# A change to a kernel

A Trainium2 kernel in Tile. Each change is traced through the code before it is run; then its result is given, and at the end why.

## The inputs

From the reference program:

~~~python
D_MODEL = 1024
BATCH = 1
SEQ = 512
DEPTH = 2
N_MIXERS = 2
CHUNK = 64
A_HEADS = 8
A_DK = 128
A_DV = 128
A_CONV = 5
A_W = A_HEADS * A_DK
A_VW = A_HEADS * A_DV
A_CONV_CH = 2 * A_W + A_VW
A_IN = 2 * A_W + 2 * A_VW + 4 * A_HEADS
B_HEADS = 4
B_DK = 128
B_DV = 256
B_RANK = 16
B_TAU = 16.0
B_KW = B_HEADS * B_DK
B_VW = B_HEADS * B_DV
B_IN = 2 * B_KW + 2 * B_VW + 2 * B_RANK
D_FF = 4 * D_MODEL
DEEPNORM_ALPHA = (2 * DEPTH) ** 0.25
DEEPNORM_BETA = (8 * DEPTH) ** -0.25
LN_EPS = 1e-5
RMS_EPS = 1e-6
N_A_LAYERS = (DEPTH + 1) // 2
N_B_LAYERS = DEPTH // 2
kernel_name = "hybrid_gdn_gla_deepnorm_encoder"
F32 = jnp.float32
_drawn_inputs = setup_inputs
def setup_inputs(seed: int = 0) -> dict:
    key = jax.random.key(seed)
    ks = jax.random.split(key, 20)
    nrm = jax.random.normal
    x = nrm(ks[0], (BATCH, SEQ, D_MODEL), F32)
    a_w_in = nrm(ks[1], (N_A_LAYERS, D_MODEL, A_IN), F32) * D_MODEL ** -0.5
    a_conv = nrm(ks[2], (N_A_LAYERS, A_CONV, A_CONV_CH), F32) * A_CONV ** -0.5
    a_alog = jnp.log(jax.random.uniform(ks[3], (N_A_LAYERS, 2, A_HEADS), F32, 1.0, 16.0))
    dt = jnp.exp(jax.random.uniform(ks[4], (N_A_LAYERS, 2, A_HEADS), F32, math.log(1e-3), math.log(1e-1)))
    a_dt_bias = dt + jnp.log(-jnp.expm1(-dt))
    a_norm_g = 1.0 + 0.02 * nrm(ks[5], (N_A_LAYERS, A_DV), F32)
    a_w_out = nrm(ks[6], (N_A_LAYERS, A_VW, D_MODEL), F32) * (A_VW ** -0.5 * DEEPNORM_BETA)
    b_w_in = nrm(ks[7], (N_B_LAYERS, D_MODEL, B_IN), F32) * D_MODEL ** -0.5
    b_gate_w2 = nrm(ks[8], (N_B_LAYERS, 2, B_RANK, B_KW), F32) * B_RANK ** -0.5
    b_gate_b = 0.1 * nrm(ks[9], (N_B_LAYERS, 2, B_KW), F32)
    b_norm_g = 1.0 + 0.02 * nrm(ks[10], (N_B_LAYERS, B_DV), F32)
    b_w_out = nrm(ks[11], (N_B_LAYERS, B_VW, D_MODEL), F32) * (B_VW ** -0.5 * DEEPNORM_BETA)
    ln1_g = 1.0 + 0.02 * nrm(ks[12], (DEPTH, D_MODEL), F32)
    ln1_b = 0.02 * nrm(ks[13], (DEPTH, D_MODEL), F32)
    mlp_w1 = nrm(ks[14], (DEPTH, D_MODEL, D_FF), F32) * D_MODEL ** -0.5
    mlp_w2 = nrm(ks[15], (DEPTH, D_FF, D_MODEL), F32) * (D_FF ** -0.5 * DEEPNORM_BETA)
    ln2_g = 1.0 + 0.02 * nrm(ks[16], (DEPTH, D_MODEL), F32)
    ln2_b = 0.02 * nrm(ks[17], (DEPTH, D_MODEL), F32)
    return {"x": x, "a_w_in": a_w_in, "a_conv": a_conv, "a_alog": a_alog, "a_dt_bias": a_dt_bias,
            "a_norm_g": a_norm_g, "a_w_out": a_w_out, "b_w_in": b_w_in, "b_gate_w2": b_gate_w2,
            "b_gate_b": b_gate_b, "b_norm_g": b_norm_g, "b_w_out": b_w_out, "ln1_g": ln1_g,
            "ln1_b": ln1_b, "mlp_w1": mlp_w1, "mlp_w2": mlp_w2, "ln2_g": ln2_g, "ln2_b": ln2_b}
def setup_inputs(seed=0):
    import zlib
    import numpy as np
    out = dict(_drawn_inputs(seed))
    spreads = {}
    factors = {'a_norm_g': 8.0, 'b_gate_b': 6.308, 'b_norm_g': 8.0}
    for name, (base, spread) in spreads.items():
        noise = np.random.default_rng([zlib.crc32(name.encode()), seed]).standard_normal(out[name].shape)
        drawn = base * np.exp(spread * noise) if base else spread * noise
        out[name] = __import__('jax').numpy.asarray(drawn.astype(out[name].dtype))
    for name, factor in factors.items():
        out[name] = (out[name] * factor).astype(out[name].dtype)
    return out
~~~

## The kernel

This version passes the check below. Parts that the changes do not touch are left out, as marked.

~~~python
import contextlib
import math
import numpy as np
import concourse.bass as bass
from concourse import mybir
from concourse.masks import make_identity
F32 = mybir.dt.float32
F32R = mybir.dt.float32r
BF16 = mybir.dt.bfloat16
F16 = mybir.dt.float16
AF = mybir.ActivationFunctionType
ALU = mybir.AluOpType
AX = mybir.AxisListType
PSUM = bass.MemoryType.PSUM
P = 128
S = 512
D = 1024
KT = D // P
NT = S // P
# ... lines 20 to 23 left out
class Ctx:
    def __init__(self, tc, nc, pools):
        self.tc, self.nc = tc, nc
        self.const, self.big, self.wst, self.whl, self.small = pools
        nc_ = nc
        self.ident = self.const.tile([P, P], F32, name="ident")
        make_identity(nc_, self.ident[:, :])
        self.xth = self.xtl = self.xt = None
        self.cols = None
        self.dma_i = 0
        nc.scalar.preload_act_table_set("natural_log_exp_and_others")
    def dma(self, out, in_):
        self.dma_i += 1
        eng = self.nc.sync
        eng.dma_start(out, in_)
    def exp_ln_after(self, ins):
        with self.tc.issue_after(ins.ins):
            self.nc.scalar.preload_act_table_set("natural_log_exp_and_others")
# ... lines 42 to 47 left out
    def in_order(self, engine):
        traced = self.nc.cur_bb.bb.instructions
        last = traced[-1]
        yield
        start = next(k for k in reversed(range(len(traced))) if traced[k] is last) + 1
        prev = None
        for i in list(traced[start:]):
            if i.engine == engine:
                if prev is not None:
# ... lines 57 to 61 left out
    def banks(self, **bufs):
        with contextlib.ExitStack() as es:
            self.psum = {tag: es.enter_context(self.tc.tile_pool(name="ps" + tag, bufs=n, space=PSUM))
                         for tag, n in bufs.items()}
            yield
    def bank(self, shape, dt, name, tag):
        return self.psum[tag].tile(list(shape), dt, name=name, tag=tag)
    def split(self, src, shape, pool=None):
        nc = self.nc
        if pool is None:
            hi = self.whl.tile(shape, F32R, name="wh", tag="wh")
            lo = self.whl.tile(shape, F32R, name="wl", tag="wl")
        else:
            pool, hi, lo, bufs = pool
            hi = pool.tile(shape, F32R, name=hi, tag=hi, bufs=bufs)
            lo = pool.tile(shape, F32R, name=lo, tag=lo, bufs=bufs)
# ... lines 78 to 87 stand in the diff
        return self.split(st, [P, 2, 512], pool)
    def mm3(self, ps, ah, al, bh, bl, start, stop, stick=False, **kw):
        mm = self.nc.tensor.matmul
        mm(ps, ah, bh, start=start, stop=False, **kw)
        with self.tc.high_priority() if stick else contextlib.nullcontext():
            mm(ps, ah, bl, start=False, stop=False, **kw)
            mm(ps, al, bh, start=False, stop=stop, **kw)
    def stack(self, src, times):
        nc = self.nc
        n = src.shape[-1]
        both = self.whl.tile([P, KT, n * (times + 1)], F32R, name="ws", tag="wh")
        hi = both[:, :, :n * times]
        if times > 1:
            nc.scalar.copy(hi.rearrange("p k (i n) -> p k i n", n=n), src.unsqueeze(2).to_broadcast([P, KT, times, n]))
        else:
            nc.scalar.copy(hi, src)
        self.low = nc.vector.tensor_tensor(both[:, :, n * times:], src, both[:, :, :n].bitcast(F32), ALU.subtract)
        return both, n * times
    def stacked(self, ps, w, n, xh, xl, start, stop):
        mm = self.nc.tensor.matmul
        mm(ps[:w.shape[-1]], w, xh, start=start, stop=stop, skip_group_check=True)
        mm(ps[:n], w[:, :n], xl, start=False, stop=stop, skip_group_check=True)
    def proj_cm(self, w, c0, tag, n=P, name="pj", parts=None):
        wh, wl = parts or self.wcols(w, c0, n)
        ps = self.bank([P, S], F32, name=name, tag=tag)
        for k in range(KT):
            self.mm3(ps[:n, :], wh[:, k, :], wl[:, k, :], self.xth[:, k, :], self.xtl[:, k, :],
                     k == 0, k == KT - 1)
        return ps
    def proj_halves(self, specs, between=None):
        between = between or {}
        out = [self.bank([P, S], F32, name=name, tag=tag) for _, name, tag in specs]
        for hf in range(2):
            sl = slice(hf * 256, hf * 256 + 256)
# ... lines 122 to 131 left out
    def new_x(self):
        self.xth = self.big.tile([P, KT, S], F32R, name="xth", tag="xth")
        self.xtl = self.big.tile([P, KT, S], F32R, name="xtl", tag="xtl")
    def xpose(self, t, src, tags=("tp",), qs=(0, 1), warm=None):
        nc = self.nc
        for q in qs:
# ... lines 138 to 143 left out
            hi = self.xth[:, 4 * q:4 * q + 4, t * P:(t + 1) * P]
            lo = self.xtl[:, 4 * q:4 * q + 4, t * P:(t + 1) * P]
            if self.cols is not None:
                cols, room = self.cols
# ... lines 148 to 152 left out
            last = nc.scalar.copy(hi, ps)
            nc.vector.tensor_tensor(lo, ps, hi.bitcast(F32), ALU.subtract)
        return last
    def xposes(self, t, *tags):
        src = self.xt[t]
# ... lines 158 to 162 left out
    def whiten(self, xs):
        nc = self.nc
        st = self.small.tile([P, 2, 6], F32, name="bst", tag="bst1", bufs=3)
# ... lines 166 to 196 left out
    def load_ln(self, g, b, tile, after=None):
        out = []
        for i in range(4):
            t = tile(i)
            src = (g, b)[i // 2]
# ... lines 202 to 206 left out
    def layernorm(self, z, out, par, last=False, split=1):
        nc = self.nc
        w = 512 // split
        st = self.small.tile([P, 2 * split, 6], F32, name="bst", tag=f"bst{split}", bufs=(4, 3, 2)[split])
        mv = self.small.tile([P, 2], F32, name="bmv", tag="bmv")
        rstd = self.small.tile([P, 1], F32, name="rstd", tag="rstd")
        for i in range(2 * split):
            nc.vector.bn_stats(st[:, i, :], z[i // split][:, i % split * w:i % split * w + w])
        nc.vector.bn_aggr(mv, st)
        self.rsqrt(rstd, mv[:, 1:2], 1, 1.0, LN_EPS)
        for q in range(2):
            nc.vector.scalar_tensor_tensor(out[q], z[q], mv[:, 0:1], par[q], ALU.subtract, ALU.mult)
        for q in range(2):
            if last or q == 0:
                nc.vector.scalar_tensor_tensor(out[q], out[q], rstd[:, 0:1], par[2 + q], ALU.mult, ALU.add)
            else:
                nc.scalar.mul(out[q], out[q], rstd[:, 0:1])
# ... lines 224 to 228 left out
    def out_part(self, w, ks, lhs, z, tag, hf):
        nc = self.nc
        ws = [self.wrows(w, k * P, hf * 512) for k in ks[::2]]
        for t in range(NT):
            ps = self.bank([P, 512], F32, name="oa", tag=tag)
            sl = slice(t * P, (t + 1) * P)
            for i, k in enumerate(ks):
                ah, al = lhs(k, sl)
                wh, wl = ws[i // 2]
                self.mm3(ps, ah, al, wh[:, i % 2, :], wl[:, i % 2, :], i == 0, i == len(ks) - 1)
            nc.vector.scalar_tensor_tensor(z[t][hf], z[t][hf], ALPHA, ps, ALU.mult, ALU.add)
    def out_pieces(self, w, ks, lhs, z, tag, halves=(0, 1), piece=2):
# ... lines 241 to 247 stand in the diff
                    wh, wl = ws[i // 2]
                    self.mm3(ps, ah, al, wh[:, i % 2, :], wl[:, i % 2, :], i == 0, i == len(ks) - 1)
                    if i == len(ks) - 1:
                        self.nc.vector.scalar_tensor_tensor(z[t][hf], z[t][hf], ALPHA, ps, ALU.mult, ALU.add)
                    if i % piece == piece - 1:
                        yield 0.68 * piece, 0.0
    def out_last(self, w, ks, lhs, z, tags, par, homes=None, xtags=("tp",), late=0, room=None):
        nc = self.nc
        homes = iter(homes or [None] * len(ks))
        ws = [[self.wrows(w, k * P, hf * 512, next(homes)) for k in ks[::2]] for hf in range(2)]
        banks = {}
        self.cols = room and (par, room)
        def part(t, hf, js):
            sl = slice(t * P, (t + 1) * P)
            if (t, hf) not in banks:
                banks[t, hf] = self.bank([P, 512], F32, name="ob", tag=tags[(2 * t + hf) % len(tags)])
                if not room:
                    nc.tensor.matmul(banks[t, hf], self.ident, z[t][hf], start=True, stop=False)
            for i in js:
                ah, al = lhs(ks[i], sl)
                wh, wl = ws[hf][i // 2]
                self.mm3(banks[t, hf], ah, al, wh[:, i % 2, :], wl[:, i % 2, :], room is not None and i == 0, i == len(ks) - 1)
        n, m = len(ks), len(ks) // 2
        with self.in_order(mybir.EngineType.PE) if late else contextlib.nullcontext():
            if late:
                for t in range(2):
                    for hf in range(2):
                        part(t, hf, range(m))
            for t in range(NT):
                for hf in range(2):
                    part(t, hf, range(m if late and t < 2 else 0, n))
                    if hf == 0 and 0 < late <= t:
                        self.xpose(t - late, self.xt[t - late], xtags)
                    if room:
                        nc.vector.tensor_tensor(self.xh(t)[hf], z[t][hf], banks[t, hf], ALU.add)
                if room:
                    self.whiten(self.xh(t))
                else:
                    self.layernorm([banks[t, hf] for hf in range(2)], self.xh(t), par, last=late and t == NT - 1)
                if not late:
                    self.xpose(t, self.xt[t], xtags)
        return [t for t in range(NT - late, NT)]
def mlp(c, w1, w2, g, b, left, before=None, out=None):
    tc, nc = c.tc, c.nc
    V, A, T = nc.vector, nc.scalar, nc.tensor
    G = 4
    GF = FF // G // P
    HF = GF // 2
    HT = S // 2
    with c.banks(pj=2, X=2, Y=2, Z=2), tc.tile_pool(name="mlp", bufs=2) as pool:
# ... lines 298 to 309 left out
        def raw():
            return pool.tile([P, 2, 512], F32, name="w2r", tag="w2r", bufs=8)
        def load(gi, i, j, after=None):
            for q in range(2):
                load_part(gi, i, j, q, after)
        def load_part(gi, i, j, q, after=None):
# ... lines 316 to 324 left out
        def t_pair(i):
            return tuple(pool.tile([P, HF, HT], F32R, name=f"t{2 * i + j}", tag=f"t{2 * i + j}", bufs=1) for j in range(2))
        def x_block(i, j):
            return tuple(t[:, HF * j:HF * j + HF, HT * i:HT * i + HT] for t in (c.xth, c.xtl))
        def combos():
            f = lambda t: t.bitcast(F32)
            tmp = pool.tile([P, 2, HF, HT], F32, name="tx", tag="h", bufs=3)
            u, v = tmp[:, 0], tmp[:, 1]
            a12, a21, a22 = x_block(0, 1), x_block(1, 0), x_block(1, 1)
            op = {1: x_block(0, 0), 2: a12, 4: a22}
            def pair_of(i, src, dst):
                A.copy(dst[0], src)
                V.tensor_tensor(dst[1], src, f(dst[0]), ALU.subtract)
                op[i] = dst
            def diff(out, a, b):
                V.tensor_tensor(out, f(a[0]), f(b[0]), ALU.subtract)
                V.tensor_tensor(out, out, f(a[1]), ALU.add)
                V.tensor_tensor(out, out, f(b[1]), ALU.subtract)
            def neg(out, a, b):
                V.scalar_tensor_tensor(out, a, -1.0, f(b[0]), ALU.mult, ALU.subtract)
                V.tensor_tensor(out, out, f(b[1]), ALU.subtract)
            diff(v, a22, a21)
            yield op
            pair_of(5, v, t_pair(0))
            yield op
            diff(u, op[1], a21)
            yield op
            neg(v, u, a22)
            yield op
            pair_of(6, v, t_pair(1))
            yield op
            if before:
                for t in range(NT):
                    c.affine(t, lnp)
                    yield op
            neg(v, v, a12)
            yield op
            pair_of(3, v, t_pair(2))
            yield op
            while not_done:
                yield op
            pair_of(7, u, a21)
        def urgent():
            return tc.high_priority()
        def pairs(op, hs):
            raws, ws = {}, {}
# ... lines 371 to 374 left out
                    raws[n, i] = t = c.wst.tile([P, KT, P], F32, name="wst", tag="wst")
# ... lines 376 to 396 left out
            def bank():
                return c.bank([P, S], F32, name="pq", tag="pj")[:, :HT]
# ... lines 399 to 404 left out
            for n in range(N):
# ... lines 406 to 414 left out
                Z = bank()
# ... lines 416 to 447 left out
        def pair(src, where="ah"):
            return c.split(src, [P, HF, HT], pool=ring(where))
        def add(t, hf, ps, op=ALU.add, cs=slice(0, 512)):
# ... lines 451 to 477 left out
        def seconds(hs, tail):
# ... lines 479 to 489 left out
            def banks(tag):
                return [c.bank([P, 512], F32, name="p" + tag, tag=tag) for _ in range(2)]
# ... lines 492 to 503 left out
            for m, (gi, i) in enumerate(seq):
# ... lines 505 to 507 left out
                Z = None if m == 0 else Z
                if m == 1:
                    Z = banks("Z")
# ... lines 511 to 538 left out
        def last(gi, hs):
# ... lines 540 to 577 left out
            def part(ps, t, hf, ks, cs=slice(0, 512)):
                sl = slice(t % 2 * P, t % 2 * P + P)
                for k in ks:
                    wh, wl = ws[4 * hf + k // 2]
                    ah, al = a[t // 2, k // HF]
                    c.mm3(ps[:, cs], ah[:, k % HF, sl], al[:, k % HF, sl], wh[:, k % 2, cs], wl[:, k % 2, cs],
                          k == 0, k == GF - 1)
# ... lines 585 to 613 left out
        specs = [(c.wcols(w1, f * P, pool=ring("ah") if f == 3 else None), "pj", ("pj", "pj", "X", "X")[f]) for f in range(4)]
        if before:
            rows = iter(pool.tile([P, 4, 4, P], F32, name="yt", tag="h", bufs=3)[:, i] for i in range(4))
# ... lines 617 to 621 left out
        with c.in_order(mybir.EngineType.PE), c.in_order(mybir.EngineType.Pool):
            hs = {0: h}
# ... lines 624 to 669 left out
        for _ in range(n):
# ... lines 671 to 675 left out
def sel_masks(c, pool, tmp, mark):
# ... lines 677 to 679 left out
    for w in (1, 2, 4, 8, 16, 32, 64, 128):
        f = tmp().rearrange("p (a b) -> p a b", b=w)
        first = nc.gpsimd.memset(f, 1.0)
# ... lines 683 to 690 left out
        if w != 2:
# ... lines 692 to 694 left out
            else:
                nc.gpsimd.tensor_tensor(prev, fl, prev, ALU.subtract)
# ... lines 697 to 700 left out
B_H, B_DV = 4, 256
class GlaConst:
    def __init__(self, c, pool, gate_b, norm_g, cols, ln):
        self.pool = pool
        self.load = lambda: (c.ln_cols(cols, *ln), self.fetch(c, pool, gate_b, norm_g))
    def fetch(self, c, pool, gate_b, norm_g):
        nc = c.nc
        self.gb = pool.tile([P, 2, B_H], F32, name="gb", bufs=1)
        ins = nc.gpsimd.dma_start(self.gb, gate_b.rearrange("n (h p) -> p n h", p=P), allow_slow_non_contiguous=True)
        c.after(ins, c.low)
        self.ngb = pool.tile([P, 2, B_H], F32, name="ngb", bufs=1)
        nc.gpsimd.tensor_scalar(self.ngb, self.gb, -1.0, None, ALU.mult)
        self.gcol = pool.tile([P, B_DV // P], F32, name="gcol", bufs=1)
        ins = nc.gpsimd.dma_start(self.gcol, norm_g.rearrange("(i p) -> p i", p=P), allow_slow_non_contiguous=True)
        c.after(ins, c.low)
# ... lines 716 to 729 stand in the diff
        gl3 = pool.tile([P, S], F32R, name="gl3", tag="gl3", bufs=1)
        nc.scalar.copy(gl3, gps)
        nc.vector.tensor_tensor(gl3[low, :], gps[low, :], gl3[low, :].bitcast(F32), ALU.subtract)
        w2f = c.wst.tile([P, 2, S], F32, name="w2f", tag="wst")
        nc.gpsimd.memset(w2f, 0.0)
        for d in range(2):
            for i in range(4):
                r = 32 * i + 16 * d
                c.dma(w2f[r:r + 16, d, :], gate_w2[d])
        low = slice(32, 64)
        w23 = pool.tile([P, 2, S], F32R, name="w23", tag="w23", bufs=1)
# ... lines 741 to 769 stand in the diff
                        heads[h + 1].gates(s // 32)
                level = heads[h + 1].levels() if h + 1 < H else iter(())
                heads[h].states(behind, level)
                after = heads[h].norm
            behind(2)
# ... lines 775 to 787 stand in the diff
        c, h = self.c, self.h
        V, A = c.nc.vector, c.nc.scalar
        gl3, w23, gb, ngb, _ = self.consts
        if d == 0:
            self.F = self.pool.tile([P, 2, S], F32, name="F", tag="F", bufs=2)
        ps = c.bank([P, S], F32, name="lg", tag="tp")
        c.nc.tensor.matmul(ps, w23[:, d, h * P:(h + 1) * P], gl3, start=True, stop=True)
        e = self.t2("ge", 1)
        A.activation(e, ps, AF.Abs, bias=gb[:, d, h:h + 1])
        A.activation(e, e, AF.Exp, scale=-1.0)
        A.activation(e, e, AF.Ln, bias=1.0)
        r = self.t2("gr", 1)
        A.activation(r, ps, AF.Relu, bias=ngb[:, d, h:h + 1], scale=-1.0)
        V.tensor_tensor(r, r, e, ALU.add)
        A.activation(self.F[:, 1 - d, :], r, AF.Exp, scale=-1.0 / 16.0)
    def qk(self, ps=None):
        c, h = self.c, self.h
        A = c.nc.scalar
# ... lines 806 to 813 stand in the diff
                        if k == KT - 1:
                            self.keep(i, t, bk)
                        yield
            else:
                self.keep(i, t, ps[i])
    def keep(self, i, t, ps):
        if i == 0:
# ... lines 821 to 853 stand in the diff
        t2 = self.t2
        F = self.F
        self.E = E = pool.tile([P, 2, S], F32, name="E", tag="E", bufs=1)
        c.nc.gpsimd.memset(E, 1.0)
        self.sc = sc = pool.tile([P, NT, P], F32, name="sc", tag="sc", bufs=2)
        def blk(t, s):
            return t.rearrange("p (b two s) -> p b two s", two=2, s=s)
        def diag(t, s):
            a = t[:, 0, :]
            return bass.AP(a.tensor, a.offset, [list(a.ap[0]), [2 * s, S // (2 * s)], [S + s, 2], [1, s]])
        def score(kh, qh):
            ps = c.bank([P, NT, P], F32, name="scp", tag="ac")
            for n in range(NT):
                sl = slice(n * P, (n + 1) * P)
                T.matmul(ps[:, n, :], kh[:, sl], qh[:, sl], start=True, stop=True)
            return ps
        def bm(s):
            return self.masks[s].unsqueeze(1).to_broadcast([P, NT, P])
        k2 = t2("ge", 1)
        A.mul(k2, k, 2.0)
        s = 1
        while s < P:
            qh = t2("qh")
            V.tensor_tensor(blk(qh, s), blk(q, s), diag(F, s), ALU.mult)
# ... lines 878 to 882 left out
            nb = S // (2 * s)
            def bc(i, half, idx):
                return blk(F[:, i, :], s)[:, :, half, idx:idx + 1].to_broadcast([P, nb, s])
# ... lines 886 to 888 left out
            a = F[:, 0, :]
            x = bass.AP(a.tensor, a.offset + s, [list(a.ap[0]), [2 * s, nb], [S - 1, 2], [0, s]])
            V.tensor_tensor(diag(F, s), diag(F, s), x, ALU.mult)
            yield s
            ps = score(kh, qh)
            if s == 1:
                A.copy(sc, ps)
                V.copy_predicated(sc, bm(0), score(k2, q))
            else:
# ... lines 898 to 904 stand in the diff
        kd, qd = [], []
        for d in range(2):
            x = t2(("ge", "gr")[d], 1)
            V.tensor_tensor(x, k, E[:, d, :], ALU.mult)
            kd.append(x)
        for d in range(2):
            x = t2("qd")
            V.tensor_tensor(x, q, F[:, 1 - d, :], ALU.mult)
            qd.append(x)
        kt = []
        for d in range(2):
            behind(1)
            ps = c.bank([P, NT, P], F32, name="kdp", tag="tp")
            for n in range(NT):
                T.transpose(ps[:, n, :], kd[d][:, n * P:(n + 1) * P], c.ident)
            o = pool.tile([P, NT, P], F32, name=f"kdt{d}", tag=f"kdt{d}", bufs=1)
            A.copy(o, ps)
# ... lines 922 to 924 left out
        for i in range(NT - 1):
            for d in range(2):
                if i < 2 and d == 0:
                    behind(1)
                n = i if d == 0 else NT - 1 - i
                ps = c.bank([P, B_DV], F32, name="stp", tag=("ac", "tp")[d])
                T.matmul(ps, kt[d][:, n, :], v[:, n, :], start=True, stop=True)
                nw = pool.tile([P, B_DV], F32, name=f"st{d}", tag=f"st{d}", bufs=3)
                if cur[d] is None:
                    A.copy(nw, ps)
                else:
                    tot = F[:, 1, n * P + P - 1:n * P + P] if d == 0 else F[:, 0, n * P:n * P + 1]
                    V.scalar_tensor_tensor(nw, cur[d], tot, ps, ALU.mult, ALU.add)
                states[d][n + 1 - 2 * d] = cur[d] = nw
        self.ss = c.small.tile([P, NT], F32, name="ss", tag="ss")
        self.ob = {}
        for n in (1, 2, 0, 3):
            behind(1)
            if n != 1 and n != 3:
                next(level, None)
            sl = slice(n * P, (n + 1) * P)
            ops = c.bank([P, B_DV], F32, name="op", tag=("ac", "tp")[n % 2])
            mm = [(sc[:, n, :], v[:, n, :])] + [(qd[d][:, sl], states[d][n]) for d in range(2) if n in states[d]]
            for i, (l, r) in enumerate(mm):
# ... lines 949 to 956 stand in the diff
        V, A, T = c.nc.vector, c.nc.scalar, c.nc.tensor
        gcol = self.consts[-1]
# ... lines 959 to 971 stand in the diff
NEG = -1e30
class GdnConst:
    def __init__(self, c, pool, pz, w_in, a_log, dt_bias, conv_w, norm_g, behind):
        self.c, self.pool = c, pool
        nc = c.nc
        G, V = nc.gpsimd, nc.vector
        self.cum = [pool.tile([P, P], F32, name=f"cum{d}", tag="vn", bufs=9) for d in range(2)]
        self.ones = pool.tile([P, P], F32, name="ones", tag="vn", bufs=9)
        V.memset(self.ones, 1.0)
        self.pz = pz
        self.eps = pool.tile([P, 2], F32, name="eps", bufs=1)
        V.memset(self.eps[:, 0:1], 1e-6)
        V.memset(self.eps[:, 1:2], math.log(0.5 * P * RMS_EPS))
        self.ng = pool.tile([P, 1], F32, name="ng", bufs=1)
        self.cw = pool.tile([P, 5, 24], F32, name="cw", bufs=1)
        with c.in_order(mybir.EngineType.Pool):
            self.gates(w_in, a_log, dt_bias, conv_w, norm_g, behind)
            self.masks()
    def tri(self, t, d, strict, keep, drop):
        G = self.c.nc.gpsimd
        first = G.memset(t, keep)
        G.affine_select(out=t, in_=t, compare_op=ALU.is_gt if strict else ALU.is_ge, fill=drop, base=0,
                        pattern=[[1 - 2 * d, P]], channel_multiplier=2 * d - 1)
        return first
    def masks(self):
        c, pool = self.c, self.pool
        G = c.nc.gpsimd
        self.idb = pool.tile([P, P], BF16, name="idb", bufs=1)
        G.tensor_copy(self.idb, c.ident)
# ... lines 1001 to 1045 left out
    def gates(self, w_in, a_log, dt_bias, conv_w, norm_g, behind):
        c, pool = self.c, self.pool
        nc = c.nc
        G, V = nc.gpsimd, nc.vector
        M = 4 * A_H
# ... lines 1051 to 1056 left out
        st = c.wst.tile([P, KT, M], F32, name="bst", tag="wst")
# ... lines 1058 to 1063 left out
        G.dma_start(self.ng, norm_g.unsqueeze(1), allow_slow_non_contiguous=True)
        with c.tc.issue_after(behind.ins):
            ws = c.stack(st, 1)
# ... lines 1067 to 1104 left out
        self.last = V.tensor_tensor(y, y, bc(coef, M), ALU.mult)
# ... lines 1106 to 1111 left out
        self.gc = pool.tile([P, NT, 2, 8], F32, name="gc", bufs=1)
# ... lines 1113 to 1118 left out
def gdn(c, w_in, conv_w, a_log, dt_bias, norm_g, w_out, ln_g, ln_b, x, gc):
    tc, nc = c.tc, c.nc
    with c.banks(ch=2, pj=3, tp=1, ac=2), tc.tile_pool(name="gdn", bufs=1) as pool:
# ... lines 1122 to 1125 left out
        last = load_x(c, x, ("ac", "ch", "tp"), pz[64])
        g = GdnConst(c, pool, pz, w_in, a_log, dt_bias, conv_w, norm_g, last)
        hi = [c.big.tile([P, 2, S], F32R, name=f"oh{t}", tag=f"xt{t}") for t in range(NT)]
        lo = [pool.tile([P, S], F32R, name="ol", tag="ol", bufs=A_H) for h in range(A_H)]
        heads = [GdnHead(c, pool, g, h, w_in, hi[h // 2][:, h % 2, :], lo[h]) for h in range(A_H)]
        lhs = lambda k, sl: (hi[k // 2][:, k % 2, sl], lo[k][:, sl])
        z = [[None, None] for t in range(NT)]
        early = list(range(6))
# ... lines 1134 to 1147 left out
        T = 41
# ... lines 1149 to 1185 left out
class GdnHead:
    def __init__(self, c, pool, g, h, w_in, ohi, olo):
        self.c, self.pool, self.g, self.h, self.w_in, self.ohi, self.olo = c, pool, g, h, w_in, ohi, olo
    def t2(self, name, bufs, dt=F32):
# ... lines 1190 to 1192 left out
    def bank(self, name, dt=F32, shape=(P, NT, P), tag="ac"):
        return self.c.bank(shape, dt, name, tag)
# ... lines 1195 to 1199 left out
        V, A, g = self.c.nc.vector, self.c.nc.scalar, self.g
# ... lines 1201 to 1206 left out
    def project(self, done):
        c, pool, g, h = self.c, self.pool, self.g, self.h
        A = c.nc.scalar
# ... lines 1210 to 1237 left out
    def rows(self, done):
        c, pool, g, h = self.c, self.pool, self.g, self.h
        V, A, T = c.nc.vector, c.nc.scalar, c.nc.tensor
# ... lines 1241 to 1256 left out
        A.activation(lnr, ssp, AF.Ln, bias=g.eps[:, 0:1])
        rw = c.small.tile([P, NT, 2], F32, name="rw", tag="rw")
        c0 = c.small.tile([P, NT, 2], F32, name="c0", tag="c0")
        self.cj = cj = c.small.tile([P, NT, 2], F32, name="cj", tag="cj")
        gc, lnb = g.gc[:, :, :, h], g.lnb[:, :, :, h]
        lk = lnr[:, 0, :].unsqueeze(2).to_broadcast([P, NT, 2])
        V.scalar_tensor_tensor(rw, lk, -0.5, gc, ALU.mult, ALU.add)
        rs = c.small.tile([P, NT, 6], BF16, name="rsp", tag="rsp")
# ... lines 1265 to 1279 left out
        A.activation(self.heps, self.heps, AF.Exp, bias=g.eps[:, 1:2])
        self.ew = c.small.tile([P, NT, 2], F32, name="neg", tag="neg")
# ... lines 1282 to 1287 left out
    def solve(self, done):
        c, pool, g, h = self.c, self.pool, self.g, self.h
        V, A, T, G = c.nc.vector, c.nc.scalar, c.nc.tensor, c.nc.gpsimd
# ... lines 1291 to 1319 left out
        for d, ps in enumerate(eps):
# ... lines 1321 to 1358 left out
        def both(m, s):
            v = m.rearrange("p n (b two s) -> p (n b) two s", two=2, s=s)
            a, b = v[:, :, 0, :], v[:, :, 1, :]
            layout = [list(q) for q in a.ap]
            return bass.AP(a.tensor, a.offset, layout[:1] + [[b.offset - a.offset, 2]] + layout[1:])
# ... lines 1364 to 1385 left out
        ps = prod(ath, dd, 64, 0)
# ... lines 1387 to 1389 left out
        ps = prod(xd, pd, 64, 0)
# ... lines 1391 to 1404 left out
        qk = self.bank("qk")
# ... lines 1406 to 1425 left out
        ps = self.bank("ktp", tag="tp")
# ... lines 1427 to 1432 left out
    def recur(self, done):
        c, pool, g, h = self.c, self.pool, self.g, self.h
        V, A, T = c.nc.vector, c.nc.scalar, c.nc.tensor
# ... lines 1436 to 1439 left out
        def both(make):
            for d in range(2):
                make(d)
# ... lines 1443 to 1501 left out
    def finish(self, done):
# ... lines 1503 to 1506 left out
        V, A, T = c.nc.vector, c.nc.scalar, c.nc.tensor
        ss = c.small.tile([P, NT], F32, name="oss", tag="ss")
# ... lines 1509 to 1516 left out
        otp = self.bank("otp", tag="ch")
        for n in range(NT):
            T.transpose(otp[:, n, :], on[:, n, :], c.ident)
        p = pool.tile([P, S], F32, name="p", tag="fo", bufs=1)
        V.scalar_tensor_tensor(p, otp.rearrange("p n i -> p (n i)"), g.ng[:, 0:1], self.sz, ALU.mult, ALU.mult)
        A.copy(self.ohi, p)
        V.tensor_tensor(self.olo, p, self.ohi.bitcast(F32), ALU.subtract)
# ... lines 1524 to 1527 left out
def body(tc, nc, a, out):
    with contextlib.ExitStack() as es:
        def pool(name, bufs, **kw):
            return es.enter_context(tc.tile_pool(name=name, bufs=bufs, **kw))
        c = Ctx(tc, nc, (pool("const", 1), pool("big", 1), pool("wst", 3), pool("whl", 3), pool("small", 3)))
        x = a["x"][0]
        with tc.tile_pool(name="gcst", bufs=1) as gp:
            cols = c.const.tile([P, 2, KT], F32, name="cols")
            gc = GlaConst(c, gp, a["b_gate_b"][0], a["b_norm_g"][0], cols, (a["ln1_g"][1], a["ln1_b"][1]))
            left = gdn(c, a["a_w_in"][0], a["a_conv"][0], a["a_alog"][0], a["a_dt_bias"][0], a["a_norm_g"][0],
                       a["a_w_out"][0], a["ln1_g"][0], a["ln1_b"][0], x, gc)
            mlp(c, a["mlp_w1"][0], a["mlp_w2"][0], a["ln2_g"][0], a["ln2_b"][0], left)
            left = gla(c, gc, a["b_w_in"][0], a["b_gate_w2"][0], a["b_w_out"][0], cols)
        mlp(c, a["mlp_w1"][1], a["mlp_w2"][1], a["ln2_g"][1], a["ln2_b"][1], left,
            (a["ln1_g"][1], a["ln1_b"][1]), out=out[0])
def kernel(**inputs):
# ... lines 1544 to 1550 stand in the diff
        arrays[f"in_{name}"] = v
        aps[name] = nc.dram_tensor(f"in_{name}", v.shape, mybir.dt.from_np(v.dtype), kind="ExternalInput").ap()
    out = nc.dram_tensor("out_0", (1, S, D), F32, kind="ExternalOutput").ap()
    with tile.TileContext(nc) as tc:
        body(tc, nc, aps, out)
    r = run_bass_kernel_spmd(nc, [arrays], core_ids=[0])
    return r.results[0]["out_0"]
~~~

## The check

Each version is built for the chip and then run in the instruction-level simulator with its race detector on. The run must end, and the outputs must be finite and agree with the reference within bounds. A version can fail by a data race, a semaphore race, a deadlock, NaN or inf, wrong values, a read of memory that it has not written, or a refusal by the build. The simulator fills memory that was never written with NaN and refuses most reads of bytes that still belong to an earlier tile. Tile gives a tile its slot at its first write; tiles of one tag take their slots in the order in which the code first writes them, while other ready work may be reordered; a deadlock over slots is found when the kernel is built. The race detector takes semaphore waits and drains, with what follows from them, as order. Queue order serves between TensorE's matmuls and transposes, except in the row-tile case below; on another engine it does not order a compute instruction's write after an earlier compute instruction's read, whatever the distance. It also counts as data races, when nothing orders them, two engines on one PSUM bank and 32-partition quadrant, reads included; two matmuls from different row tiles of one tiling mode into one bank and quadrant; and two Pool instructions in which different Q7 cores both read or both write the same 16 partitions, the cores being counted from each operand's start partition. A wait on an engine's compute instruction covers its earlier compute instructions. Most reads of SBUF or PSUM bytes last written under another tensor's name are refused, padding included.

## Change 1, to the kernel above

~~~diff
--- before.py
+++ after.py
@@ -78,10 +78,18 @@
         nc.scalar.copy(hi, src)
         self.low = nc.vector.tensor_tensor(lo, src, hi.bitcast(F32), ALU.subtract)
         return hi, lo
-    def wcols(self, w, c0, n=P, pool=None):
+    def split_by_dma(self, src, shape):
+        nc = self.nc
+        hi = self.whl.tile(shape, F32R, name="wh", tag="wh")
+        lo = self.whl.tile(shape, F32R, name="wl", tag="wl")
+        nc.scalar.copy(hi, src)
+        nc.scalar.mul(lo, hi.bitcast(F32), -1.0)
+        nc.gpsimd.dma_start(lo, src, accum_op=ALU.add)
+        return hi, lo
+    def wcols(self, w, c0, n=P, pool=None, by_dma=False):
         st = self.wst.tile([P, KT, n], F32, name="wst", tag="wst")
         self.dma(st, w[:, c0:c0 + n].rearrange("(k p) n -> p k n", p=P))
-        return self.split(st, [P, KT, n], pool)
+        return self.split_by_dma(st, [P, KT, n]) if by_dma else self.split(st, [P, KT, n], pool)
     def wrows(self, w, r0, c0, pool=None):
         st = self.wst.tile([P, 2, 512], F32, name="wst", tag="wst")
         self.dma(st, w[r0:r0 + 2 * P, c0:c0 + 512].rearrange("(k p) n -> p k n", p=P))
@@ -241,7 +249,7 @@
         for hf in halves:
             ws = [self.wrows(w, k * P, hf * 512) for k in ks[::2]]
             for t in range(NT):
-                ps = self.bank([P, 512], F32, name="oa", tag=tag)
+                ps = self.bank([P, 512], F32, name="oa", tag=tag[t % len(tag)] if isinstance(tag, tuple) else tag)
                 sl = slice(t * P, (t + 1) * P)
                 for i, k in enumerate(ks):
                     ah, al = lhs(k, sl)
@@ -716,14 +724,18 @@
 def gla(c, gc, w_in, gate_w2, w_out, cols):
     tc, nc = c.tc, c.nc
     H = B_H
-    with c.banks(ac=2, tp=2, pj=4), tc.tile_pool(name="gla", bufs=2) as pool:
-        oth = pool.tile([P, KT, S], F32R, name="oth", tag="oth", bufs=1)
-        otl = pool.tile([P, KT, S], F32R, name="otl", tag="otl", bufs=1)
+    with c.banks(ac=2, tp=2, X=2, Y=2), tc.tile_pool(name="gla", bufs=2) as pool:
+        o_tiles = {}
+        def o_pair(hs):
+            if hs not in o_tiles:
+                names = (("oth", "otl"), ("c7", "c3"))[hs]
+                o_tiles[hs] = [pool.tile([P, KT // 2, S], F32R, name=("oth", "otl")[i], tag=names[i], bufs=1) for i in range(2)]
+            return o_tiles[hs]
         gst = c.wst.tile([P, KT, 32], F32, name="gst", tag="wst")
         base = 2 * H * P + 2 * H * B_DV
         c.dma(gst, w_in[:, base:base + 32].rearrange("(k p) n -> p k n", p=P))
         specs = [(c.stack(gst, 3), "gps", "ac")]
-        specs += [(c.wcols(w_in, c0), nm, "pj") for c0, nm in ((0, "pjq"), (H * P, "pjk"))]
+        specs += [(c.wcols(w_in, c0), nm, "XY"[nm == "pjk"]) for c0, nm in ((0, "pjq"), (H * P, "pjk"))]
         with c.in_order(mybir.EngineType.PE):
             gps, *qk0 = c.proj_halves(specs, dict(zip(((2, 0), (2, 4)), c.xposes(NT - 1, "tp", "tp"))))
         low = slice(64, 96)
@@ -741,29 +753,33 @@
         nc.scalar.copy(w23, w2f)
         nc.vector.tensor_tensor(w23[low], w2f[low], w23[low].bitcast(F32), ALU.subtract)
         g = (gl3, w23, gc.gb, gc.ngb, gc.gcol)
-        heads = [GlaHead(c, pool, h, w_in, g, gc.masks, oth, otl) for h in range(H)]
+        heads = [GlaHead(c, pool, h, w_in, g, gc.masks, o_pair) for h in range(H)]
         z = [c.xh(t) for t in range(NT)]
-        lhs = lambda k, sl: (oth[:, k, sl], otl[:, k, sl])
+        lhs = lambda k, sl: tuple(t[:, k % 4, sl] for t in o_pair(k // 4))
         early = list(range(KT // 2))
+        vr = GlaValues(c, pool, w_in, heads)
         with c.in_order(mybir.EngineType.PE):
             list(heads[0].qk(qk0))
             heads[0].gates(0)
             heads[0].gates(1)
             def stream():
-                for h in range(H):
-                    yield from heads[h].vr()
-                    yield from heads[h + 1].qk() if h + 1 < H else c.out_pieces(w_out, early, lhs, z, "pj")
+                yield from vr.products(0)
+                yield from heads[1].qk()
+                yield from heads[2].qk()
+                yield from vr.products(2)
+                yield from heads[3].qk()
+                yield from c.out_pieces(w_out, early, lhs, z, ("X", "Y"))
             work = stream()
             def behind(n):
                 for _ in range(n):
                     next(work, None)
-            behind(8)
+            behind(11)
             after = None
             level = heads[0].levels()
             next(level)
             for h in range(H):
                 for s in level:
-                    behind(0 if s == 2 else 4 if s == 4 else 3)
+                    behind(FILL[h].get(s, 3))
                     if s == 8 and after:
                         after()
                     if s in (16, 32) and h + 1 < H:
@@ -775,13 +791,159 @@
             after()
             behind(99)
         c.new_x()
-        return c.out_last(w_out, list(range(KT // 2, KT)), lhs, z, ("pj",), cols,
-                          [None, (pool, "v", "sr", 2), (pool, "F", "F", 2), (pool, "v", "sr", 2)], late=2,
+        return c.out_last(w_out, list(range(KT // 2, KT)), lhs, z, ("X", "Y"), cols,
+                          [None, (pool, "c5h", "c5l", 1), (pool, "F", "F", 2), (pool, "c6h", "c6l", 1)], late=2,
                           room=lambda: pool.tile([P, 4, P], F32, name="yt", tag="kh", bufs=2))
+FILL = [{2: 0, 4: 4}, {2: 0, 4: 4}, {2: 0, 4: 4}, {2: 0, 4: 4}]
+class GlaValues:
+    ORDER = (1, 2, 5, 6, 7, 4, 3)
+    BY_DMA = (2, 7, 4, 3)
+    STEPS = {1: ((0, 0),), 5: ((0, 1),), 6: ((1, 1),), 4: ((1, 0),), 2: ((1, 0),), 7: ((0, 1), (1, 1)), 3: ((1, 1),)}
+    def __init__(self, c, pool, w_in, heads):
+        self.c, self.pool, self.w_in, self.heads = c, pool, w_in, heads
+        self.op = {}
+    def block(self, i, j):
+        hk, ht = KT // 2, S // 2
+        return tuple(t[:, hk * j:hk * j + hk, ht * i:ht * i + ht] for t in (self.c.xth, self.c.xtl))
+    def combos(self, u):
+        c, pool, op = self.c, self.pool, self.op
+        V, A = c.nc.vector, c.nc.scalar
+        f = lambda t: t.bitcast(F32)
+        K2, HT = KT // 4, S // 2
+        v = [pool.tile([P, K2, HT], F32, name="cv", tag=f"kdt{i}", bufs=1) for i in range(2)]
+        u = [u[:, i * K2:(i + 1) * K2, :] for i in range(2)]
+        part = lambda x, i: tuple(t[:, i * K2:(i + 1) * K2, :] for t in x)
+        a11, a12, a21, a22 = [self.block(i, j) for i in range(2) for j in range(2)]
+        op.update({1: a11, 2: a12, 4: a22})
+        def diff(out, a, b):
+            V.tensor_tensor(out, f(a[0]), f(b[0]), ALU.subtract)
+            V.tensor_tensor(out, out, f(a[1]), ALU.add)
+            V.tensor_tensor(out, out, f(b[1]), ALU.subtract)
+        def neg(out, a, b):
+            V.scalar_tensor_tensor(out, a, -1.0, f(b[0]), ALU.mult, ALU.subtract)
+            V.tensor_tensor(out, out, f(b[1]), ALU.subtract)
+        def pair_of(i, src, names):
+            op[i] = [pool.tile([P, KT // 2, HT], F32R, name=n, tag=n, bufs=1) for n in names]
+            for k in range(2):
+                hi, lo = part(op[i], k)
+                A.copy(hi, src[k])
+                V.tensor_tensor(lo, src[k], f(hi), ALU.subtract)
+        both = lambda fn, out, a, b: [fn(out[k], a[k] if isinstance(a, list) else part(a, k), part(b, k)) for k in range(2)]
+        both(diff, v, a22, a21)
+        yield
+        pair_of(5, v, ("c5h", "c5l"))
+        yield
+        both(diff, u, a11, a21)
+        yield
+        both(neg, v, u, a22)
+        yield
+        pair_of(6, v, ("c6h", "c6l"))
+        yield
+        t = [pool.tile([P, KT // 2, S], F32R, name=n, tag=n, bufs=1) for n in ("c7", "c3")]
+        for i, x, src in ((7, t[0], u), (3, t[1], v)):
+            if i == 3:
+                both(neg, v, v, a12)
+            op[i] = [x[:, :2, :].rearrange("p a (b t) -> p (a b) t", b=2), x[:, 2:, :].rearrange("p a (b t) -> p (a b) t", b=2)]
+            for k in range(2):
+                hi, lo = part(op[i], k)
+                A.copy(hi, src[k])
+                V.tensor_tensor(lo, src[k], f(hi), ALU.subtract)
+            yield
+    def products(self, h):
+        c, pool = self.c, self.pool
+        V, A, G = c.nc.vector, c.nc.scalar, c.nc.gpsimd
+        heads = self.heads[h:h + 2]
+        for x in heads:
+            x.vs = pool.tile([P, NT, 2 * B_DV], F32, name="vs", tag="vs", bufs=2)
+        vs = [x.vs for x in heads]
+        raw, ws = {}, {}
+        def fetch(t, i, j, q, add):
+            rows = slice((4 * i + 2 * q) * P, (4 * i + 2 * q + 2) * P)
+            v0 = 2 * B_H * P + (h + j) * B_DV
+            for n, c0 in enumerate((v0, v0 + B_H * B_DV)):
+                dst = t[:, :, n * B_DV:(n + 1) * B_DV]
+                src = self.w_in[rows, c0:c0 + B_DV].rearrange("(k p) n -> p k n", p=P)
+                if add:
+                    G.dma_start(dst, src, accum_op=ALU.add)
+                else:
+                    c.dma(dst, src)
+        def load(i, q):
+            if i in (5, 6, 4):
+                t = raw[1, q]
+            elif i == 1:
+                t = pool.tile([P, 2, 2 * B_DV], F32, name="ch", tag="ch", bufs=2)
+            else:
+                t = c.wst.tile([P, 2, 2 * B_DV], F32, name="wst", tag="wst")
+            for n, b in enumerate(self.STEPS[i]):
+                fetch(t, *b, q, n > 0 or i in (5, 6, 4))
+            raw[i, q] = t
+        def split(i, q):
+            t = raw[i, q]
+            ws[i, q] = c.split_by_dma(t, [P, 2, 2 * B_DV]) if i in self.BY_DMA else c.split(t, [P, 2, 2 * B_DV])
+        first = self.combos(vs[1][:, 0:2, :].rearrange("p a (b t) -> p (a b) t", b=2)) if h == 0 else iter(())
+        order = self.ORDER
+        for q in range(2):
+            load(1, q)
+        for q in range(2):
+            load(2, q)
+        for q in range(2):
+            split(1, q)
+            load(5, q)
+        next(first, None)
+        for m, i in enumerate(order):
+            nx = order[m + 1] if m + 1 < len(order) else None
+            if i == 1:
+                X = [c.bank([P, 2 * B_DV], F32, name="pjv", tag="X") for _ in range(2)]
+            elif i in (2, 5):
+                Y = [c.bank([P, 2 * B_DV], F32, name="pjv", tag="Y") for _ in range(2)]
+            bk = Y if i in (2, 5, 3) else X
+            for un in range(4):
+                q, j = divmod(un, 2)
+                if nx and j == 0:
+                    split(nx, q)
+                    nn = {2: 6, 5: 7, 6: 4, 7: 3}.get(nx if nx != 2 else None)
+                    if i == 1:
+                        pass
+                    if nx == 5:
+                        load(6, q)
+                        load(7, q)
+                    elif nx == 6:
+                        load(4, q)
+                    elif nx == 7:
+                        load(3, q)
+                if j == 1:
+                    next(first, None)
+                wh, wl = ws[i, q]
+                ah, al = self.op[i]
+                sl = slice(j * P, (j + 1) * P)
+                for k in (2 * q, 2 * q + 1):
+                    c.mm3(bk[j], ah[:, k, sl], al[:, k, sl], wh[:, k % 2, :], wl[:, k % 2, :],
+                          i in (1, 2, 5) and k == 0, k == 3, skip_group_check=True)
+                if q:
+                    with c.tc.high_priority():
+                        if i == 1:
+                            A.copy(vs[0][:, j, :], X[j])
+                        elif i == 2:
+                            V.tensor_tensor(vs[0][:, j, :], vs[0][:, j, :], Y[j], ALU.add)
+                        elif i == 5:
+                            A.mul(vs[1][:, 2 + j, :], Y[j], -1.0)
+                        elif i == 6:
+                            A.mul(vs[1][:, j, :], X[j], -1.0)
+                        elif i == 7:
+                            V.tensor_tensor(vs[1][:, 2 + j, :], vs[1][:, 2 + j, :], X[j], ALU.subtract)
+                        elif i == 4:
+                            A.copy(vs[0][:, 2 + j, :], X[j])
+                        else:
+                            V.tensor_tensor(vs[1][:, j, :], vs[1][:, j, :], Y[j], ALU.subtract)
+                if i == order[-1] and un == 3:
+                    for x in vs:
+                        last = A.activation(x[:, :, B_DV:], x[:, :, B_DV:], AF.Silu)
+                    c.exp_ln_after(last)
+                yield
 class GlaHead:
-    def __init__(self, c, pool, h, w_in, consts, masks, oth, otl):
+    def __init__(self, c, pool, h, w_in, consts, masks, o_pair):
         self.c, self.pool, self.h, self.w_in = c, pool, h, w_in
-        self.consts, self.masks, self.oth, self.otl = consts, masks, oth, otl
+        self.consts, self.masks, self.o_pair = consts, masks, o_pair
     def t2(self, name, bufs=2):
         return self.pool.tile([P, S], F32, name=name, tag=name, bufs=bufs)
     def gates(self, d):
@@ -806,8 +968,8 @@
         self.q, self.k = self.t2("q"), self.t2("k")
         for i, (t, nm) in enumerate(((self.q, "pjq"), (self.k, "pjk"))):
             if ps is None:
-                wh, wl = c.wcols(self.w_in, (i * B_H + h) * P)
-                bk = c.bank([P, S], F32, name=nm, tag="pj")
+                wh, wl = c.wcols(self.w_in, (i * B_H + h) * P, by_dma=True)
+                bk = c.bank([P, S], F32, name=nm, tag="XY"[i])
                 for k in range(KT):
                     c.mm3(bk, wh[:, k, :], wl[:, k, :], c.xth[:, k, :], c.xtl[:, k, :], k == 0, k == KT - 1)
                     if k % 2:
@@ -821,33 +983,6 @@
             self.c.nc.scalar.mul(t, ps, float(P) ** -0.5)
         else:
             self.c.nc.scalar.copy(t, ps)
-    def vr(self):
-        c, h, pool = self.c, self.h, self.pool
-        A = c.nc.scalar
-        v0 = 2 * B_H * P + h * B_DV
-        r0 = v0 + B_H * B_DV
-        self.v = pool.tile([P, NT, B_DV], F32, name="v", tag="v", bufs=2)
-        self.sr = pool.tile([P, NT, B_DV], F32, name="sr", tag="sr", bufs=2)
-        ps = None
-        for q in range(KT // 2):
-            st = c.wst.tile([P, 2, 2 * B_DV], F32, name="wst", tag="wst")
-            rows = slice(2 * q * P, 2 * (q + 1) * P)
-            for i, c0 in enumerate((v0, r0)):
-                c.dma(st[:, :, i * B_DV:(i + 1) * B_DV], self.w_in[rows, c0:c0 + B_DV].rearrange("(k p) n -> p k n", p=P))
-            wh, wl = c.split(st, [P, 2, 2 * B_DV])
-            if ps is None:
-                ps = [c.bank([P, 2 * B_DV], F32, name="pjv", tag="pj") for _ in range(NT)]
-            for t in range(NT):
-                sl = slice(t * P, (t + 1) * P)
-                for j in range(2):
-                    k = 2 * q + j
-                    c.mm3(ps[t], c.xth[:, k, sl], c.xtl[:, k, sl], wh[:, j, :], wl[:, j, :], k == 0, k == KT - 1)
-                if q == KT // 2 - 1:
-                    A.copy(self.v[:, t, :], ps[t][:, :B_DV])
-                    last = A.activation(self.sr[:, t, :], ps[t][:, B_DV:], AF.Silu)
-                    if t == NT - 1:
-                        c.exp_ln_after(last)
-                yield
     def levels(self):
         c, pool, q, k = self.c, self.pool, self.q, self.k
         V, A, T = c.nc.vector, c.nc.scalar, c.nc.tensor
@@ -898,7 +1033,8 @@
                 V.copy_predicated(sc, bm(s), ps)
             s *= 2
     def states(self, behind, level):
-        c, pool, q, k, v, sc = self.c, self.pool, self.q, self.k, self.v, self.sc
+        c, pool, q, k, sc = self.c, self.pool, self.q, self.k, self.sc
+        v = self.vs[:, :, :B_DV]
         V, A, T = c.nc.vector, c.nc.scalar, c.nc.tensor
         t2 = self.t2
         F, E = self.F, self.E
@@ -949,8 +1085,7 @@
                 T.matmul(ops, l, r, start=i == 0, stop=i == len(mm) - 1)
             o = pool.tile([P, B_DV], F32, name="o", tag="o", bufs=4)
             A.copy(o, ops)
-            sq = pool.tile([P, B_DV], F32, name="sq", tag="sq", bufs=1)
-            A.activation(sq, o, AF.Square, accum_out=self.ss[:, n:n + 1])
+            A.activation(ops, o, AF.Square, accum_out=self.ss[:, n:n + 1])
             self.ob[n] = o
     def norm(self):
         c, h = self.c, self.h
@@ -959,13 +1094,12 @@
         rs = c.small.tile([P, NT], F32, name="rs", tag="rs")
         c.rsqrt(rs, self.ss, NT, 1.0 / B_DV, RMS_EPS)
         for n, o in self.ob.items():
-            V.scalar_tensor_tensor(o, o, rs[:, n:n + 1], self.sr[:, n, :], ALU.mult, ALU.mult)
+            V.scalar_tensor_tensor(o, o, rs[:, n:n + 1], self.vs[:, n, B_DV:], ALU.mult, ALU.mult)
         for i in range(2):
             ps = c.bank([P, NT, P], F32, name="otp", tag="tp")
             for n in range(NT):
                 T.transpose(ps[:, n, :], self.ob[n][:, i * P:(i + 1) * P], c.ident)
-            hi = self.oth[:, 2 * h + i, :].rearrange("p (n t) -> p n t", n=NT)
-            lo = self.otl[:, 2 * h + i, :].rearrange("p (n t) -> p n t", n=NT)
+            hi, lo = [t[:, 2 * h % 4 + i, :].rearrange("p (n t) -> p n t", n=NT) for t in self.o_pair(h // 2)]
             A.mul(hi, ps, gcol[:, i:i + 1])
             V.scalar_tensor_tensor(lo, ps, gcol[:, i:i + 1], hi.bitcast(F32), ALU.mult, ALU.subtract)
 A_H = 8
@@ -1544,7 +1678,7 @@
     import concourse.bacc as bacc
     import concourse.tile as tile
     from concourse.bass_utils import run_bass_kernel_spmd
-    nc = bacc.Bacc("TRN2", target_bir_lowering=False, num_devices=1)
+    nc = bacc.Bacc("TRN2", target_bir_lowering=False, num_devices=1, dynamic_dma_scratch_size=4096)
     arrays, aps = {}, {}
     for name in _INS:
         v = np.ascontiguousarray(inputs[name])
~~~

### Trace

1. Hunks in order.
- `split_by_dma`: new pair in whl tags "wh"/"wl"; ACT writes hi and -hi, a Pool-queue DMA adds src into lo. `wcols` gains `by_dma`.
- `out_pieces`: the bank tag may be a tuple.
- `gla`: banks pj=4 become X=2, Y=2; `oth`/`otl` become two half-size pairs, the second under tags c7/c3; new stream order, `behind(11)`, table `FILL`.
- `out_last`: tags X/Y, homes c5h/c5l and c6h/c6l.
- New `GlaValues`: seven-product scheme for two heads; tags kdt0/1, c5*, c6*, c7, c3, ch, vs.
- `GlaHead`: `qk` uses `by_dma` and tags X/Y; `vr` removed; `v`/`sr` become slices of `vs`; Square writes PSUM `ops`; norm uses `o_pair`.
- `Bacc`: `dynamic_dma_scratch_size=4096`.

2. `split_by_dma`. `nc.scalar.mul(lo, hi.bitcast(F32), -1.0)` initialises lo before the accumulate reads it, and Tile sees both accesses. Is the engine legal? The Trainium skill (DMA page) ties accumulate and cast to the Pool queue, and this DMA is issued there. It also says a float32r destination always casts; whether src would be rounded before the add, which would empty lo, it does not say. Left open.

3. Does the algebra hold? With `block(i, j)` = a (time half, K half), the left operands are a11; a12; op5 = a22-a21; op6 = a21-a11-a22; op7 = a11-a21; op4 = a22; op3 = a11-a21+a22-a12. The weights are b11; b21; b11+b12; b11+b12+b22; b12+b22; their four-block sum; b22.
- `vs[0][:, j]` = P1+P2 = a11b11+a12b21.
- `vs[1][:, 2+j]` = -P5-(P1+P6+P7): a22 gets b22, a21 gets b12, a11 cancels.
- `vs[0][:, 2+j]` = P1+P6+P7+P4 = a21b11+a22b21.
- `vs[1][:, j]` = -(P1+P6)-(P5+P3) = a11b12+a12b22.
All four are right.

4. PSUM groups. start is set only for `i in (1, 2, 5) and k == 0`; products 6, 7, 4 add to X and 3 adds to Y. No other group opens in those banks, since the stream is sequential and each [P, 512] fp32 tile fills a bank. The has_written bits stay set, so the adds are real. Square's output `ops` is fp32 and ACT may write PSUM.

5. Combos order. One `next(first)` precedes the loop (diff v), then two follow per product: during 1 come pair 5 and diff u; during 2 come neg and pair 6; during 5 come op7 and op3. Scratch u sits in `vs[1][:, 0:2]`, which is first overwritten by product 6's `A.mul(vs[1][:, j, :], ...)`, after op7 copied it. This closes. The accumulating loads into `raw[1, q]` follow the split that read it, in code order.

6. Stream count. `products` yields once per `un`: 7 x 4 = 28. `qk` yields at odd k: 4 for q, 4 for k, so 8. `out_pieces` yields 2 x 4 x 2 = 16. New stream: products(0) 1-28, qk1 29-36, qk2 37-44, products(2) 45-72, qk3 73-80, pieces 81-96.
Calls: `behind(11)` first. Head 0's `next(level)` consumes s=1; then s = 2, 4, 8, 16, 32, 64 give 0+4+3+3+3+3 = 16. `states` gives 2 (kt) + 2 (`i < 2 and d == 0`) + 4 (n loop) = 8.
Do left-out lines hide more yields or calls? On the old code the count is 8 + 4 x 24 = 104, and the old stream was 4 x 16 + 3 x 8 + 16 = 104. The exact match supports the printed counts.

7. Are head 0's values ready? Before `heads[0].states`, 11 + 16 = 27 steps have run. The two kt calls make 29, and step 28 runs product 3's last unit and Silu. The first `T.matmul(ps, kt[d][:, n, :], v[:, n, :], ...)` comes after step 30. This closes.

8. Is head 1's k ready when its levels start? `level = heads[h + 1].levels()` is created before `states`, and runs first at `next(level, None)` for n = 2. By then: 27, +2 = 29, +2 = 31, n=1 makes 32, n=2 makes 33.
Step 29 starts `heads[1].qk()`, which sets `self.q, self.k` to fresh tiles. Steps 29-32 are q at k = 1, 3, 5, 7, with `keep` for q in 32. Step 33 is only the first two contraction blocks of the k projection. `keep` for k, the only writer (`self.c.nc.scalar.copy(t, ps)`), runs at step 36.
The first `next(level)` at step 33 runs `k2 = t2("ge", 1)` and `A.mul(k2, k, 2.0)`: a read of head 1's k tile with no write yet issued. Tile derives order from accesses recorded so far, so the later copy becomes a write after this read, not its producer. Then `kh` and the s=1 scores take the same k.
Old code: 8 + 16 = 24 steps had run before states, and vr0 + qk1 = 24, so k was written. The removed `vr` took 16 steps; `products(0)` takes 28, while the lead grew only from 8 to 11. The shortage is 3 steps.

9. Does the same happen later? Head 1 starts at 35 and enters states at 51; qk2 ended at 44. Head 2 enters states at 75 and first steps head 3's levels at 81; qk3 ends at 80. Only head 1 is short.

10. Slots. products(2) writes head 3's `vs` at step 55, while head 1's slot is held until norm(1), traced near step 66. Product 7, from step 61, must wait for X to be read. norm(1)'s reads depend on states(1), whose matmuls precede step 61 on PE, so they can be scheduled. No cycle. c7/c3 are reused by norm(2) at about step 90, after products(2) ends at 72.

11. Space and scratch: c5*, c6* and ch grow the pool and the scratch cut gives some back; the total cannot be formed from the printed lines. Whether 4096 suffices for the Pool DMAs is not decided there either.

12. Ranking: step 8 is certain on every schedule, because trace order is fixed by Python, and it is met while head 1's first level is traced or when that read runs. The DMA rounding question is only possible and later. A builder that objects to a read of a tile with no slot would meet the same fault. Forecast: a read of a never-written k tile of head 1.

Verdict before the run: it reads memory that it has not written, or goes out of bounds (chance of passing: 10 in 100).

### Result

The version read memory that it had not written, or went out of bounds.

~~~text
RuntimeError: Attempt to read data for sbuf tensor k_9712 (id: 1251) accessed memory that's potentially conflicting with
  - h_7876 (line 330, 
~~~

## Trying a fix

Step 8 found this fault: k_9712 is head 1's k tile, read at step 33 before its copy at step 36. h_7876 is the earlier owner of those bytes; line 330 belongs to that cut entry. Three steps must move ahead of head 0's states without shifting head 1's.

~~~diff
--- before.py
+++ after.py
@@ -795,5 +795,5 @@
                           [None, (pool, "c5h", "c5l", 1), (pool, "F", "F", 2), (pool, "c6h", "c6l", 1)], late=2,
                           room=lambda: pool.tile([P, 4, P], F32, name="yt", tag="kh", bufs=2))
-FILL = [{2: 0, 4: 4}, {2: 0, 4: 4}, {2: 0, 4: 4}, {2: 0, 4: 4}]
+FILL = [{2: 3, 4: 4}, {2: 0, 4: 1}, {2: 0, 4: 4}, {2: 0, 4: 4}]
 class GlaValues:
     ORDER = (1, 2, 5, 6, 7, 4, 3)
~~~

Head 0 enters states at 30, so n=2 reaches step 36 and k is copied before `next(level, None)`. Head 1 repays three at s=4: norm(0) stays at 42, states at 51, and its last output matmuls at 59, before product 7 at 61, which a lasting shift would have overtaken and deadlocked. No tile grows. A rounding or race fault in the accumulating DMAs may still hide. Chance of passing: 80 in 100.

The patched version passed the check.

The run confirms that reading k after its copy clears the check (the patched version was not run on a chip). The patch cures the fault and keeps the whole change; it gives up three steps of fill at head 1's `s == 4`. "must move ahead of head 0's states" is too strong: before head 1's first `next(level, None)` suffices, so the three steps could also run inside head 0's `states`, ahead of that call. Wherever they are added, `behind(11)` included, they must still be repaid before head 1's last output matmuls, as here at `s == 4`, or the shift lasts. The deadlock under a lasting shift follows from trace order, and no run tested it.

## Why change 1 failed

The rule is the check's: it refuses most reads of bytes that still belong to an earlier tile, this one among them. The order comes from the code: a read traced before its tile's copy gets no wait on that copy. Before the change, head 0's `vr` and head 1's `qk` filled exactly the 24 steps run before head 0's `states`. A chip would be harmed (not run): the instructions are recorded read first, so head 1's first-level work would use leftover bytes.

The trace in hindsight. Step 8 decided it, and its shortage of 3 is what the patched version adds ahead of head 1's first level. Step 6's totals recount: 96 new stream steps, and 104 on both sides of the old count. They rest partly on assuming that left-out lines hide no yields or `behind` calls; the passing run fits this.

Steps 9 and 10 recount too, and still apply from head 1's `s == 8` on, because the patched version takes its three steps back at `s == 4`. Head 1 enters `states` at 51 as before, and head 3's k is first read at step 81, after its end at 80.

The doubts left open in steps 2 and 11, accumulation into a float32r tile and the space with 4096 bytes of scratch, concern lines that the patched version leaves alone. It passed with them, so they do not fail this check; on a chip they are not run.

To carry over. When a generator's work is reordered behind a fixed number of `next` calls, count the steps run at each consumer's first read and compare them with the step that writes its tile, including calls made early from another head's phase.
